# A change to a kernel

A Trainium2 kernel in Tile. Each change is traced through the code before it is run; then its result is given, and at the end why.

## The inputs

From the reference program:

~~~python
D_MODEL = 1024
BATCH = 1
SEQ = 512
DEPTH = 1
N_HEADS = 8
HEAD_DIM = 64
D_ATT = N_HEADS * HEAD_DIM
IDX_HEADS = 8
IDX_DIM = 32
TOPK_MAX = 256
Q_BLOCK = 128
D_RNN = 1024
RNN_BLOCKS = 16
RNN_BW = D_RNN // RNN_BLOCKS
CONV_W = 4
LRU_C = 8.0
D_FF = 2816
EPS = 1e-6
SPLITS = (D_ATT, HEAD_DIM, HEAD_DIM, IDX_HEADS * IDX_DIM, IDX_DIM, IDX_HEADS,
          D_RNN, D_RNN, D_MODEL, D_MODEL)
N_IN = sum(SPLITS)
kernel_name = "hybrid_dsa_rglru_macaron"
_drawn_inputs = setup_inputs
def setup_inputs(seed: int = 0) -> dict:
    key = jax.random.key(seed)
    ks = jax.random.split(key, 24)
    f32 = jnp.float32
    def w(k, shape, fan_in):
        return jax.random.normal(k, shape, f32) * (fan_in ** -0.5)
    def gain(k, shape):
        return 1.0 + 0.01 * jax.random.normal(k, shape, f32)
    u = jax.random.uniform(ks[13], (DEPTH, D_RNN), f32, minval=0.9, maxval=0.999)
    a0 = u ** (1.0 / LRU_C)
    lam = jnp.log(a0) - jnp.log1p(-a0)
    return {
        "x": jax.random.normal(ks[0], (BATCH, SEQ, D_MODEL), f32),
        "ffn1_norm": gain(ks[1], (DEPTH, D_MODEL)),
        "ffn1_wg": w(ks[2], (DEPTH, D_MODEL, D_FF), D_MODEL),
        "ffn1_wu": w(ks[3], (DEPTH, D_MODEL, D_FF), D_MODEL),
        "ffn1_wd": w(ks[4], (DEPTH, D_FF, D_MODEL), D_FF),
        "mix_norm": gain(ks[5], (DEPTH, D_MODEL)),
        "w_in": w(ks[6], (DEPTH, D_MODEL, N_IN), D_MODEL),
        "conv_w": w(ks[7], (DEPTH, CONV_W, D_RNN), CONV_W),
        "conv_b": 0.01 * jax.random.normal(ks[8], (DEPTH, D_RNN), f32),
        "rg_wa": w(ks[9], (DEPTH, RNN_BLOCKS, RNN_BW, RNN_BW), RNN_BW),
        "rg_ba": 0.01 * jax.random.normal(ks[10], (DEPTH, D_RNN), f32),
        "rg_wx": w(ks[11], (DEPTH, RNN_BLOCKS, RNN_BW, RNN_BW), RNN_BW),
        "rg_bx": 0.01 * jax.random.normal(ks[12], (DEPTH, D_RNN), f32),
        "rg_lam": lam,
        "w_att_proj": w(ks[14], (DEPTH, D_ATT, D_MODEL), D_ATT),
        "w_rnn_proj": w(ks[15], (DEPTH, D_RNN, D_MODEL), D_RNN),
        "w_out": w(ks[16], (DEPTH, D_MODEL, D_MODEL), D_MODEL),
        "ffn2_norm": gain(ks[17], (DEPTH, D_MODEL)),
        "ffn2_wg": w(ks[18], (DEPTH, D_MODEL, D_FF), D_MODEL),
        "ffn2_wu": w(ks[19], (DEPTH, D_MODEL, D_FF), D_MODEL),
        "ffn2_wd": w(ks[20], (DEPTH, D_FF, D_MODEL), D_FF),
        "final_norm": gain(ks[21], (D_MODEL,)),
    }
def setup_inputs(seed=0):
    import zlib
    import numpy as np
    out = dict(_drawn_inputs(seed))
    spreads = {}
    factors = {'ffn1_norm': 8.0,
     'mix_norm': 7.183,
     'conv_b': 12.101,
     'rg_ba': 64.0,
     'rg_bx': 64.0,
     'ffn2_norm': 55.463,
     'final_norm': 30.109}
    for name, (base, spread) in spreads.items():
        noise = np.random.default_rng([zlib.crc32(name.encode()), seed]).standard_normal(out[name].shape)
        drawn = base * np.exp(spread * noise) if base else spread * noise
        out[name] = __import__('jax').numpy.asarray(drawn.astype(out[name].dtype))
    for name, factor in factors.items():
        out[name] = (out[name] * factor).astype(out[name].dtype)
    return out
~~~

## The kernel

This version passes the check below. Parts that the changes do not touch are left out, as marked.

~~~python
from contextlib import ExitStack
import numpy as np
import concourse.bass as bass
import concourse.tile as tile
from concourse import mybir
from concourse._compat import with_exitstack
from concourse.masks import make_identity
F32 = mybir.dt.float32
F32R = mybir.dt.float32r
AF = mybir.ActivationFunctionType
ALU = mybir.AluOpType
P = 128
S = 512
D = 1024
KD = D // P
DFF = 2816
KF = DFF // P
NH = 8
HD = 64
TOPK = 128
QB = 128
NQ = S // QB
EPS = 1e-6
NEG = -3.0e38
TAKEN = -3.4e38
SPLIT = -3.2e38
ENGINES = {mybir.EngineType.PE, mybir.EngineType.DVE, mybir.EngineType.Activation, mybir.EngineType.Pool, mybir.EngineType.SP}
CHUNKS = ((0, 7), (7, 14), (14, 22))
EARLY, LATE, SLACK, HEADS = 0.3, 1.0, 1.5, 4
AHEAD = 3
SLACKI = 2.5
GROUP = 2
AS = 3
SLOTS = 60
RAWS = 3
QLAG = 10.0
WARM = 8
HS = S // 2
LEAD = 4
APART = 10
DIRECT = 4
ORDER = """
# ... lines 43 to 47 left out
V_CW, V_CB, V_BA, V_BX, V_LAM = 32, 64, 72, 80, 88
NV = 96
class Plan:
    HOP = {"PE": 0.2, "DVE": 0.12, "ACT": 0.12, "POOL": 0.15, "SP": 0.0, "DMA": 0.0}
    SAME = 0.08
    def __init__(self):
        self.clear()
    def clear(self):
        self.time = dict.fromkeys(("PE", "DVE", "ACT", "POOL", "SP", "DMA"), 0.0)
        self.ready, self.read, self.writer, self.table = {}, {}, {}, None
        self.live = {}
    def rewind(self):
        self.time = dict.fromkeys(self.time, 0.0)
        self.ready, self.read, self.writer = {}, {}, {}
    def seen(self, name, by):
        writer = self.writer.get(name)
        if writer is None:
            return -1.0
        return self.ready[name] + ((0.0 if by == "PE" else self.SAME) if writer == by else self.HOP[writer])
    def engine(self, which, engine):
        return Planned(self, which, engine)
    def add(self, which, cost, outs, ins):
        start = self.time[which]
        for i in ins:
            start = max(start, self.seen(i.name, which))
        for o in outs:
            start = max(start, self.ready.get(o.name, -1.0), self.read.get(o.name, -1.0))
        end = self.time[which] = start + cost
        for i in ins:
            self.read[i.name] = max(end, self.read.get(i.name, 0.0))
        for o in outs:
            self.ready[o.name], self.writer[o.name] = end, which
    def copy(self, out, src):
        size = int(np.prod(out.shape)) * 4
        self.add("SP", 0.65, (), (src,))
        if out.shape[0] == P:
            for n in (self.ready, self.read):
                self.time["SP"] = max(self.time["SP"], n.get(out.name, 0.0))
        self.time["DMA"] = max(self.time["DMA"], self.time["SP"]) + size / 3.4e5
        self.writer[out.name] = "DMA"
        self.ready[out.name] = self.read[src.name] = self.time["DMA"] + (3.0 if out.shape[0] == P else QLAG)
    def take(self, tag, tile):
        self.live.setdefault(tag, {})[tile.name] = False
        return tile
    def drop(self, *tiles):
        for held in self.live.values():
            for t in tiles:
                if t.name in held:
                    held[t.name] = True
    def free(self, tag, bufs):
        held, now = self.live.setdefault(tag, {}), self.time["PE"]
        for n in [n for n, dropped in held.items() if dropped and self.read.get(n, 0.0) + 0.2 < now]:
            del held[n]
        return bufs - len(held)
class Planned:
    TABLES = {"Exp": "exp", "Tanh": "exp", "Silu": "silu", "Sqrt": "sqrt", "Sigmoid": "sigmoid"}
    def __init__(self, plan, which, engine):
        self.plan, self.which, self.engine = plan, which, engine
# ... lines 106 to 130 left out
    def dma_start(self, out, src, **kw):
        self.plan.copy(out, src)
        return self.engine.dma_start(out, src, **kw)
    def __getattr__(self, name):
        call = getattr(self.engine, name)
        def emit(*args, **kw):
            given = list(args) + list(kw.values())
            aps = [a for a in given if hasattr(a, "space")]
            outs = aps[:1] + ([kw["accum_out"]] if "accum_out" in kw else [])
            if name == "tensor_tensor_reduce":
                outs.append(args[-1])
            self.plan.add(self.which, self.cost(name, aps, given, "accum_out" in kw), outs, aps[1:])
            return call(*args, **kw)
        return emit
@with_exitstack
def hybrid_kernel(ctx, tc, xt, vec, w1u, w1d, wm, wki, wrg, watt, wrnn, wout, w2u, w2d, both):
# ... lines 147 to 150 left out
    V, A = plan.engine("DVE", nc.vector), plan.engine("ACT", nc.scalar)
    G, T = plan.engine("POOL", nc.gpsimd), plan.engine("PE", nc.tensor)
    Q = plan.engine("SP", nc.sync)
    const = ctx.enter_context(tc.tile_pool(name="const", bufs=1))
    resid = ctx.enter_context(tc.tile_pool(name="resid", bufs=1))
    big = ctx.enter_context(tc.tile_pool(name="big", bufs=SLOTS))
    ptp = ctx.enter_context(tc.tile_pool(name="ptp", bufs=1))
    raw = ctx.enter_context(tc.tile_pool(name="raw", bufs=RAWS))
    wsp = ctx.enter_context(tc.tile_pool(name="wsp", bufs=3))
    tmp = ctx.enter_context(tc.tile_pool(name="tmp", bufs=4))
    patt = ctx.enter_context(tc.tile_pool(name="patt", bufs=3))
    small = ctx.enter_context(tc.tile_pool(name="small", bufs=4))
    psp = ctx.enter_context(tc.tile_pool(name="psp", bufs=4, space=bass.MemoryType.PSUM))
# ... lines 164 to 166 left out
    def nm(s):
        cnt[0] += 1
        return f"{s}_{cnt[0]}"
    def slot(dt=F32, name="s"):
        return plan.take("slot", big.tile([P, S], dt, tag="slot", name=nm(name)))
    def work(name="t", cols=S):
        return plan.take("tmp", tmp.tile([P, cols], F32, tag="tmp", name=nm(name)))
    def awork(name="a"):
        return patt.tile([P, S], F32, tag="att", name=nm(name))
    def psum(tag="mm"):
        return psp.tile([P, S], F32, tag=tag, name=nm(tag))
    def psaux():
        return psum("aux")
    vt = const.tile([P, NV], F32, name="vt")
    x = [resid.tile([P, S], F32, name=f"x{k}") for k in range(KD)]
    ident = const.tile([P, P], F32, name="ident")
    mean = const.tile([P, P], F32, name="mean")
    epst = const.tile([P, 1], F32, name="epst")
    acc = resid.tile([P, S], F32, name="acc")
    rstd = resid.tile([P, S], F32, name="rstd")
    def col(base, k):
        return vt[:, base + k:base + k + 1]
    WMAX = KD * P
    def wtiles(cols):
        r = raw.tile([P, WMAX], F32, tag="raw", name=nm("wr"))[:, :cols]
        h = wsp.tile([P, WMAX], F32R, tag="wh", name=nm("wh"))[:, :cols]
        l = wsp.tile([P, WMAX], F32R, tag="wl", name=nm("wl"))[:, :cols]
        return r, h, l
    def wsplit(r, h, l):
        A.activation(h, r, AF.Copy)
        V.tensor_sub(l, r, f(h))
    def wload(src, cols):
        r, h, l = wtiles(cols)
        Q.dma_start(r, src)
        wsplit(r, h, l)
        return h, l
    def mm3(ps, w, c, y, start, stop):
        h, l = w
        yh, yl = y
        T.matmul(ps, h[:, c], yh, start=start, stop=False)
        T.matmul(ps, h[:, c], yl, start=False, stop=False)
        T.matmul(ps, l[:, c], yh, start=False, stop=stop)
    def gemm(ps, w, ys, ks, first=True, last=True, m=P, since=0, upto=None):
        n = len(ks)
        for i, k in list(enumerate(ks))[since:upto]:
            mm3(ps, w, slice(i * m, (i + 1) * m), ys[k], first and i == 0, last and i == n - 1)
    def split(src, h, l):
        A.activation(h, src, AF.Copy)
        V.tensor_sub(l, src, f(h))
    def square(k, sq, E):
        if E is A:
            A.activation(sq, x[k], AF.Square)
        else:
            E.tensor_mul(sq, x[k], x[k])
    def norm_sum(k):
        if k == 0:
            square(k, acc, A)
        else:
            sq = work("sq")
            square(k, sq, A)
            V.tensor_add(acc, acc, sq)
            plan.drop(sq)
    def norm_tile(k, g, sums=True):
        if sums:
            norm_sum(k)
        yh, yl = slot(F32R, "yh"), slot(F32R, "yl")
        A.activation(yh, x[k], AF.Copy, scale=col(g, k))
        V.scalar_tensor_tensor(yl, x[k], col(g, k), f(yh), op0=ALU.mult, op1=ALU.subtract)
        return yh, yl
    def waits(which, *tiles, aux=0, att=0, slots=0, key=None, mm=0, tmps=0):
        return which, tiles, aux, att, slots, key, mm, tmps
    def norm_steps(*sums, blocks=range(NQ)):
        pc, n = psaux(), len(blocks)
        for i, a in enumerate(sums):
            if i:
                yield waits("PE", a)
            for j, b in enumerate(blocks):
                T.matmul(pc[:, j * QB:(j + 1) * QB], a[:, b * QB:(b + 1) * QB], mean, start=i + j == 0,
                         stop=i == len(sums) - 1 and j == n - 1)
        yield waits("ACT", pc)
        sd = small.tile([P, NQ], F32, tag="st", name=nm("sd"))[:, :n]
        A.activation(sd, pc.rearrange("p (b c) -> p b c", c=QB)[:, :n, 0], AF.Sqrt, bias=epst)
        yield waits("DVE", sd)
        rs = small.tile([P, NQ], F32, tag="m8", name=nm("rs"))[:, :n]
        V.reciprocal(rs, sd)
        yield waits("PE", rs)
        pb = psaux()[:, :n * QB]
        for j in range(n):
            T.transpose(pb[:, j * QB:(j + 1) * QB], rs[:, j:j + 1].to_broadcast([P, P]), ident)
        yield waits("ACT", pb)
        A.activation(rstd[:, blocks[0] * QB:(blocks[-1] + 1) * QB], pb, AF.Copy)
    def norm_rest(steps):
        for _ in steps:
            pass
    lo, hi = slice(0, HS), slice(HS, S)
    def moving_operands(g):
        moving.update((n, []) for n in ("n11", "b21", "t2", "t1", "r", "q", "n22"))
        held = []
        for k in ("pth", "ptl"):
            t = ptp.tile([P, NQ * S], F32R, tag=k, name=nm("cm"))
            held.extend(t[:, i * S:(i + 1) * S] for i in range(NQ))
        def rounded(name, src, sign=1.0):
            o = held.pop(0) if len(held) else slot(F32R, "cm")
            moving[name].append(o)
            A.activation(o[:, lo], src, AF.Copy, scale=sign)
            return o, src
        def moved(name, src, soon=False):
            o, _ = rounded(name, src)
            if soon:
                V.tensor_sub(o[:, hi], src, f(o[:, lo]))
                return
            A.activation(o[:, hi], src, AF.Copy, scale=-1.0)
            G.dma_start(o[:, hi], src, accum_op=ALU.add)
        def negated(o, src):
            V.scalar_tensor_tensor(o[:, hi], src, -1.0, f(o[:, lo]), op0=ALU.mult, op1=ALU.subtract)
# ... lines 282 to 304 left out
    def ffn_act(pg, pu):
        tg, tu = work("tg"), slot(F32, "h")
        V.tensor_mul(tg, pg, rstd)
        A.activation(tg, tg, AF.Silu)
        V.tensor_mul(tu, pu, rstd)
        V.tensor_mul(tu, tu, tg)
        return tu
    def ffn_up(y, wu, n0, hs, g, waiting=(), given=()):
        H = KD // 2 * P
        f0 = n0 + DIRECT
        count = KF - f0
        ws = []
        direct = [(n, j) for n in range(n0, f0) for j in range(2)]
        raws, split_, sums, gates = list(given), [], [], []
        def fetch():
            if len(raws) < len(direct):
                r = raw.tile([P, WMAX], F32, tag="raw", name=nm("wr"))
                Q.dma_start(r, wu[direct[len(raws)]])
                raws.append(r)
        def prepare_direct():
            r = raws[len(split_)]
            h, l = (wsp.tile([P, WMAX], F32R, tag=t, name=nm(t)) for t in ("wh", "wl"))
            split_.append((h, l))
            A.activation(h, r, AF.Copy)
            yield
            V.tensor_sub(l, r, f(h))
        def results_direct(d):
            n, j = direct[d]
            if j == 0:
                gates.append(work("tg"))
                V.tensor_mul(gates[-1], sums[d], rstd)
                A.activation(gates[-1], gates[-1], AF.Silu)
                yield
            else:
# ... lines 339 to 341 left out
                V.tensor_mul(h, h, gates.pop())
                hs.append(h)
        def together(*steps):
            steps = list(steps)
            while steps:
                for i in list(steps):
                    try:
                        next(i)
                    except StopIteration:
                        steps.remove(i)
        class W:
            pass
        def load(w):
# ... lines 355 to 357 left out
            o.x = raw.tile([P, WMAX], F32, tag="raw", name=nm("wr"))
# ... lines 359 to 363 left out
            Q.dma_start(o.a22, v[:, H:])
            ws.append(o)
            yield
            G.dma_start(o.s1, v[:, H:], accum_op=ALU.add)
# ... lines 368 to 375 left out
        def prepare(i):
            p, w = stream[i]
            o = ws[w]
            if i % 2 == 0:
                units.append([wsp.tile([P, WMAX], F32R, tag=t, name=nm(t)) for t in ("wh", "wl")])
# ... lines 381 to 389 left out
        def products(i):
            p, w = stream[i]
            o = ws[w]
            if p == 1:
                o.beta = psum("mm")
            elif p == 2:
                o.p2 = psum("aux")
            elif p == 5:
                o.gamma = psum("aux")
            acc_ = {2: lambda: o.p2, 5: lambda: o.gamma, 3: lambda: o.gamma}.get(p, lambda: o.beta)()[:, lo]
            h, l = (t[:, i % 2 * H:(i % 2 + 1) * H] for t in units[i // 2])
            starts, opens = p in (1, 2, 5), dict(skip_group_check=p not in (1, 2, 5))
            for j in range(KD // 2):
                c = slice(j * P, (j + 1) * P)
                m = moving[{1: "n11", 2: "b21", 6: "t2", 5: "t1", 7: "r", 4: "q", 3: "n22"}[p]][j]
                T.matmul(acc_, h[:, c], m[:, lo], start=starts and j == 0, stop=False, **opens)
                T.matmul(acc_, h[:, c], m[:, hi], start=False, stop=False, **opens)
                T.matmul(acc_, l[:, c], m[:, lo], start=False, stop=j == KD // 2 - 1, **opens)
        def results(i):
            p, w = stream[i]
            o = ws[w]
            if p == 1:
                o.t1, o.t2 = (work("tg"), work("tg")) if o.j == 0 else (awork("tu"), awork("tu"))
                A.activation(o.t1[:, lo], o.beta[:, lo], AF.Copy)
            elif p == 2:
# ... lines 415 to 417 left out
            elif p == 7:
                A.activation(o.t2[:, hi], o.beta[:, lo], AF.Copy)
                V.tensor_add(o.t2[:, hi], o.gamma[:, lo], o.t2[:, hi])
                if o.j:
                    o.h2 = slot(F32, "h")
                    V.tensor_mul(o.h2[:, hi], o.t2[:, hi], ws[w - 1].t2[:, hi])
                else:
                    A.activation(o.t2[:, hi], o.t2[:, hi], AF.Silu)
            elif p == 4:
                if o.j:
                    V.tensor_mul(o.h2[:, lo], o.beta[:, lo], ws[w - 1].t2[:, lo])
                else:
                    A.activation(o.t2[:, lo], o.beta[:, lo], AF.Silu)
            elif p == 3:
                V.scalar_tensor_tensor(o.t1[:, hi], o.gamma[:, lo], -1.0, o.t1[:, hi], op0=ALU.mult, op1=ALU.subtract)
                if o.j:
                    o.h1 = slot(F32, "h")
                    V.tensor_mul(o.h1, o.t1, ws[w - 1].t1)
                    hs.extend((o.h1, o.h2))
                else:
                    A.activation(o.t1, o.t1, AF.Silu)
        with tc.manual_schedule(engines=ENGINES):
# ... lines 440 to 443 left out
            for d, (n, j) in enumerate(direct):
                sums.append(psum(("aux", "mm")[n % 2]))
                if d == 1:
                    norm_rest(norm)
                    hs.extend(ffn_act(*p) for p in waiting)
                gemm(sums[d], split_[d], y, range(KD), last=False, upto=KD // 2)
                steps = [results_direct(d - 1)] if d else []
                if d + 2 < len(direct):
# ... lines 452 to 460 left out
                if d in (4, 6):
                    load_ = load(len(ws))
                if d >= 4:
                    next(load_, None)
# ... lines 465 to 471 left out
            for i in range(len(stream)):
# ... lines 473 to 479 left out
                else:
                    halve(hs, f0 + i + LEAD - len(stream))
                if i % 14 == 12 and i // 14 < f0:
                    halve(hs, i // 14)
                if i % 7 == 1 and len(ws) < count:
                    load_ = load(len(ws))
                next(load_, None)
            results(len(stream) - 1)
    def halve(hs, n):
        if type(hs[n]) is not tuple:
            hh, hl = slot(F32R, "hh"), slot(F32R, "hl")
            split(hs[n], hh, hl)
            hs[n] = hh, hl
    def ffn_down(hs, wd, done, tiles=KD):
        for n in range(tiles):
            po = psum(("mm", "aux")[n % 2])
            if n == 0:
                ws = [wload(wd[n, :, a * P:b * P], (b - a) * P) for a, b in CHUNKS[:2]]
                for k in range(CHUNKS[0][1]):
                    halve(hs, k)
                for i, (a, b) in enumerate(CHUNKS):
                    gemm(po, ws[i], hs, range(a, b), first=a == 0, last=b == KF)
                    if i == 0:
                        a, b = CHUNKS[2]
                        for k in range(CHUNKS[1][0], CHUNKS[1][1]):
                            halve(hs, k)
                        ws.append(wload(wd[n, :, a * P:b * P], (b - a) * P))
                        for k in range(a, b):
                            halve(hs, k)
            else:
                for a, b in CHUNKS:
                    w = wload(wd[n, :, a * P:b * P], (b - a) * P)
                    gemm(po, w, hs, range(a, b), first=a == 0, last=b == KF)
            V.scalar_tensor_tensor(x[n], po, 0.5, x[n], op0=ALU.mult, op1=ALU.add)
            done(n)
    V.memset(mean, 1.0 / D)
# ... lines 516 to 518 left out
    for _ in range(WARM):
        T.matmul(idle_ps[:, :P], mean, mean, start=True, stop=True)
    WS = [wtiles(KD * P) for _ in range(3)]
    WP = [psum() for _ in range(3)]
# ... lines 523 to 525 left out
    warm = small.tile([P, 1], F32, tag="st", name="warm")
    A.activation(warm, epst, AF.Silu)
    CH = 2
    for k in range(KD):
        if k:
            Q.dma_start(x[k], xt[k])
        if k % CH == 0:
            c = slice(k * P, (k + CH) * P)
            for i in range(3):
                Q.dma_start(WS[i][0][:, c], wsrc[i][:, c])
    AH = [ptp.tile([P, NQ * S], F32, tag=k, name=nm("ahead")) for k in ("pth", "ptl")]
    AH = [t[:, i * WMAX:(i + 1) * WMAX] for t in AH for i in range(2)]
    for r, src in zip(AH, (w1u[1, 1], w1u[2, 0], w1u[2, 1], w1u[3, 0])):
        Q.dma_start(r, src)
    def given(r):
        h, l = (wsp.tile([P, WMAX], F32R, tag=t, name=nm(t)) for t in ("wh", "wl"))
        wsplit(r, h, l)
        return h, l
    y = []
    for k in range(KD):
        y.append(norm_tile(k, V_G1, False))
        if k % CH == 0:
            c = slice(k * P, (k + CH) * P)
            for r, h, l in WS:
                wsplit(r[:, c], h[:, c], l[:, c])
        for i in range(3):
            mm3(WP[i], WS[i][1:], slice(k * P, (k + 1) * P), y[k], k == 0, k == KD - 1)
    pu, w = psum(), given(AH[0])
    for k in range(KD):
        norm_sum(k)
    gemm(pu, w, y, range(KD))
    hs = []
    ffn_up(y, w1u, 2, hs, V_G1, ((WP[0], WP[1]), (WP[2], pu)), AH[1:])
    zt = slot(F32, "zt")
    z, e, s_, s2 = (zt[:, 8 * i:8 * i + 8] for i in range(4))
    cc = const.tile([P, 8], F32, name="cc")
# ... lines 562 to 578 left out
    y = []
    ffn_down(hs, w1d, lambda n: y.append(norm_tile(n, V_GM)))
    rgw = {}
    def gate_weights(t):
        yield waits("PE", slots=2)
        r, w = slot(F32, "gr")[:, :2 * P], slot(F32R, "gw")
        h, l = w[:, :2 * P], w[:, 2 * P:]
        Q.dma_start(r, wrg[t])
        yield waits("ACT", r)
        A.activation(h, r, AF.Copy)
        yield waits("DVE", h)
        V.tensor_sub(l, r, f(h))
        plan.drop(r)
        rgw[t] = h, l
# ... lines 593 to 597 left out
    def aux():
        return plan.take("aux", psaux())
    def main():
        return plan.take("mm", psum())
    def att(name):
        return plan.take("att", awork(name))
    def due(item, slack=None):
        if item[0] is None:
            return True
        which, tiles, na, nt, ns, key, nm, nw = item[0]
        now = plan.time["PE"]
# ... lines 609 to 619 left out
    def advance(items, item):
        try:
            item[0] = next(item[1])
            return True
        except StopIteration:
            items.remove(item)
            return False
    found = []
    def masks():
# ... lines 629 to 635 left out
        for n in range(len(steps) + 4):
# ... lines 637 to 665 left out
            if n < len(steps):
# ... lines 667 to 669 left out
                pl = pls[qb, h] = aux()
                T.matmul(pl[:, :nk], QI[h][:, qb * QB:(qb + 1) * QB], KI[:, :nk], start=True, stop=True)
                if n == len(steps) - 1:
                    plan.drop(KI)
                    ready.add("index")
    def top_keys():
        for _ in range(1, NQ):
# ... lines 677 to 681 left out
            for r in range(TOPK // 8):
                m8 = small.tile([P, 8], F32, tag="m8", name=nm("m8"))
# ... lines 684 to 689 left out
    def head(qb, half, j, out, before):
        am = AM[qb]
        nk = (qb + 1) * QB
        nw = max(nk, 2 * QB)
        qs = slice(qb * QB, (qb + 1) * QB)
        h = half * 4 + j
        KH, KL = KV
        vvv = VV[0].rearrange("p (b c) -> p b c", c=P)
        yield waits("PE", QS[h], KL, aux=1)
        sc = aux()
        T.matmul(sc[:, :nw], QS[h][:, qs], KH[:, :nw], start=True, stop=False)
        T.matmul(sc[:, :nw], QS[h][:, qs], KL[:, :nw], start=False, stop=True)
        yield waits("DVE", sc, am, att=1)
        pm = att("pm")
        st = small.tile([P, 4], F32, tag="st", name=nm("st"))
# ... lines 705 to 725 left out
        if not out:
            out["n"] = 0
            for k in ("pth", "ptl"):
                out[k] = ptp.tile([P, NQ * S], F32R, tag=k, name=nm(k)).rearrange("p (b c) -> p b c", c=S)
        pth, ptl = out["pth"], out["ptl"]
        c = slice(j * QB, (j + 1) * QB)
        p3 = pt[:, :nk].rearrange("p (b c) -> p b c", c=QB)
        A.activation(pth[:, :qb + 1, c], p3, AF.Copy)
# ... lines 734 to 739 left out
        yield waits("PE", ptl, aux=1)
        po = aux()
        for b in range(qb + 1):
            T.matmul(po, vvv[:, b, :], pth[:, b, :], start=b == 0, stop=False)
            T.matmul(po, vvv[:, b, :], ptl[:, b, :], start=False, stop=b == qb)
        if qb == NQ - 1 and half:
            plan.drop(VV[0])
        yield waits("ACT", po, att=1)
        ready.add((qb, half))
        lo = att("lo")
        A.activation(lo[0:64, :], po[64:128, :], AF.Copy)
        yield waits("DVE", lo)
        v4 = lambda ap: ap[0:64, :].rearrange("p (r s c) -> p r s c", r=2, s=2)
        for r in range(2):
            for s in range(2):
                V.tensor_add(ATT[half * 2 + r][s * 64:(s + 1) * 64, qs], v4(po)[:, r, s, :], v4(lo)[:, r, s, :])
        plan.drop(po, lo)
    todo = [(qb, half, j) for qb in range(NQ) for half in range(2) for j in range(4)]
    outs = {}
    active = [[None, masks(), 0, SLACKI]]
    def tick():
        for item in list(follow):
            while due(item) and advance(follow, item):
                pass
        moved = True
        while moved:
            moved = False
# ... lines 767 to 775 left out
    def idle():
        plan.time["PE"] += 3 * S / 2.4e3
        idles.append(1)
        assert len(idles) < 500, [(i[0], i[1]) for i in follow + active]
        tick()
    idles = []
    jobs, lasts = [], {}
    def dense(src, n, ys, then, m=P):
        jobs.append((src, n, ys, then, m))
    def run_jobs():
        raws, ws, begun = [], [], []
        def fetch():
            if len(raws) < len(jobs):
                src, n, _, _, m = jobs[len(raws)][:5]
                t = wtiles(KD * P)
                Q.dma_start(t[0][:, :n * m], src)
                raws.append(t)
        def begin():
            if len(begun) < len(jobs):
                n, m = jobs[len(begun)][1], jobs[len(begun)][4]
                r, h, l = raws[len(begun)]
                if m == P:
                    A.activation(h[:, :n * P], r[:, :n * P], AF.Copy)
                else:
                    v = lambda t, w: t[:, :n * w].rearrange("p (k c) -> p k c", c=w)
                    rv, hv = v(r, m), v(h, P)
                    A.activation(hv[:, :, 0:m], rv, AF.Copy)
                    A.activation(hv[:, :, m:64], rv[:, :, 0:64 - m], AF.Copy)
                begun.append((r, h, l))
        def prepare():
            if len(ws) < len(begun):
                n, m = jobs[len(ws)][1], jobs[len(ws)][4]
                r, h, l = begun[len(ws)]
                if m == P:
                    V.tensor_sub(l[:, :n * P], r[:, :n * P], f(h[:, :n * P]))
                else:
                    v = lambda t, w: t[:, :n * w].rearrange("p (k c) -> p k c", c=w)
                    rv, hv = v(r, m), v(h, P)
                    V.tensor_sub(hv[:, :, 64:64 + m], rv, f(hv[:, :, 0:m]))
                ws.append((h, l))
        for n in range(RAWS):
            fetch()
# ... lines 818 to 823 left out
        for i, (src, n, ys, then, m, *starts) in enumerate(jobs):
# ... lines 825 to 828 left out
            for k in range(n):
                if m == P:
                    mm3(ps, ws[i], slice(k * P, (k + 1) * P), ys[k], k == 0, k == n - 1)
                else:
                    if k:
                        T.matmul(ps[:m, :], ws[i][0][:, k * P:k * P + m], ys[k][1], start=False, stop=False)
                    T.matmul(ps[:64 + m, :], ws[i][0][:, k * P:k * P + 64 + m], ys[k][0], start=k == 0, stop=k == n - 1)
                    if not k:
                        T.matmul(ps[:m, :], ws[i][0][:, k * P:k * P + m], ys[k][1], start=False, stop=False)
                if k == 1:
                    begin()
# ... lines 840 to 842 left out
                if k == n - 1:
                    ws[i] = None
                    for pair in lasts.get(i, ()):
                        plan.drop(*pair)
# ... lines 847 to 850 left out
    wi = const.tile([P, NQ * 8], F32, name="wi")
    KI = slot(F32R, "KI")
    QI = []
    for k in ("pth", "ptl"):
        q = ptp.tile([P, NQ * S], F32R, tag=k, name=nm("QI"))
        QI.extend(q[:, j * S:(j + 1) * S] for j in range(4))
    KV, VV, QS = [], [], []
    gates, ATT, rnn, hrec, RN, SGR, SGA, M, MS, y2 = [], [], [], [], [], [], [], [], [], []
    YN = []
    def index_key(ps):
        yield waits("DVE", rstd, key="norm", tmps=2)
        kw, kl = work("kw"), work("kl")
        V.tensor_mul(kl[:40, :], ps[64:104, :], rstd[64:104, :])
        V.tensor_mul(kw[:40, :], ps[:40, :], rstd[:40, :])
# ... lines 865 to 878 left out
    def index_query(t):
        def then(ps):
            yield waits("DVE", rstd, key="norm", tmps=1)
            qf = work("qf")
            V.tensor_mul(qf, ps, rstd)
            plan.drop(ps)
# ... lines 885 to 899 left out
    def normalize():
# ... lines 901 to 903 left out
        for k in range(KD):
            yield waits("DVE", rstd, tmps=1)
            t = work("yf")
            V.scalar_tensor_tensor(t, x[k], col(V_GM, k), rstd, op0=ALU.mult, op1=ALU.mult)
            yield waits("ACT", t, slots=2)
# ... lines 909 to 914 left out
    def key_value(ps):
        yield waits("DVE", ps, rstd, key="norm", tmps=1)
        kv = work("kv")
        V.tensor_mul(kv, ps, rstd)
        plan.drop(ps)
        yield waits("PE", kv, aux=1, slots=3)
        KH, KL = slot(F32R, "KH"), slot(F32R, "KL")
# ... lines 922 to 924 left out
        for b in range(NQ):
            T.transpose(pv[:, b * 64:(b + 1) * 64], kv[64:128, b * QB:(b + 1) * QB], ident[64:128, 64:128])
        for o in (slice(0, 64), slice(64, 128)):
            A.activation(KH[o, :], kv[0:64, :], AF.Copy)
        yield waits("ACT", pv)
        vvv = VV[0].rearrange("p (b c) -> p b c", c=P)
        pvv = pv[:, :4 * 64].rearrange("p (b c) -> p b c", c=64)
        A.activation(vvv[:, :, 0:64], pvv, AF.Copy)
        for o in (slice(0, 64), slice(64, 128)):
            V.tensor_sub(KL[o, :], kv[0:64, :], f(KH[0:64, :]))
        plan.drop(kv)
# ... lines 936 to 938 left out
    def query(t):
        def then(ps):
            yield waits("ACT", ps, slots=2)
            QS.extend(slot(F32R, "QS") for _ in range(2))
            o = (slice(0, 64), slice(64, 128))
            for j in range(2):
                A.activation(QS[2 * t + j][o[j], :], ps[o[j], :], AF.Copy, scale=-1.0)
# ... lines 946 to 952 left out
                for _ in range(4):
                    ATT.append(slot(F32, "ATT"))
                ready.add("QS")
        return then
    def recurrent(t):
        def then(ps):
            yield waits("ACT", ps, slots=1)
            xc = slot(F32, "xc")
            A.activation(xc, ps, AF.Identity, scale=col(V_CW + 24, t), bias=col(V_CB, t))
            yield waits("DVE", xc)
            for j in range(3):
                V.scalar_tensor_tensor(xc[:, 3 - j:], ps[:, :S - 3 + j], col(V_CW + 8 * j, t), xc[:, 3 - j:],
                                       op0=ALU.mult, op1=ALU.add)
            plan.drop(ps)
            yield waits("ACT", xc, slots=2)
            xh, xl = slot(F32R, "xh"), slot(F32R, "xl")
            A.activation(xh, xc, AF.Copy)
            yield waits("DVE", xh)
            V.tensor_sub(xl, xc, f(xh))
            while t not in rgw:
                yield waits("SP")
            yield waits("PE", xl, rgw[t][1], mm=2)
            w, pgs = rgw.pop(t), []
            for b in range(2):
                pgs.append(main())
                mm3(pgs[b], w, slice(b * P, (b + 1) * P), (xh, xl), True, True)
            plan.drop(w[0], xh, xl)
            yield waits("ACT", *pgs, slots=2)
            r, i = slot(F32, "r"), slot(F32, "i")
            A.activation(i, pgs[1], AF.Tanh, scale=0.5, bias=hb[:, t:t + 1])
            fn = AF.Identity if t % GROUP < GROUP - 1 else AF.Sigmoid
            A.activation(r, pgs[0], fn, bias=col(V_BA, t))
            plan.drop(*pgs)
            yield waits("DVE", i)
            V.scalar_tensor_tensor(i, i, 1.0, xc, op0=ALU.add, op1=ALU.mult)
            plan.drop(xc)
            gates.append((t, r, i))
            if t % GROUP < GROUP - 1:
                return
            group = gates[:]
            gates.clear()
            for _, r, _ in group[:-1]:
                A.activation(r, r, AF.Sigmoid)
            ths = []
            for t_, r, _ in group:
                yield waits("ACT", r, slots=1, tmps=1)
                c = cc[:, t_:t_ + 1]
                th = slot(F32, "th")
                A.activation(th, r, AF.Tanh, scale=c)
                A.activation(r, r, AF.Exp, scale=c)
                a2 = work("a2")
                A.activation(a2, r, AF.Square)
                yield waits("DVE", a2)
                V.scalar_tensor_tensor(th, a2, 1.0, th, op0=ALU.add, op1=ALU.mult)
                plan.drop(a2)
                ths.append(th)
            yield waits("ACT", th)
            for th in ths:
                A.activation(th, th, AF.Sqrt, scale=-1.0)
            for th, (_, r, i) in zip(ths, group):
                yield waits("DVE", i, th)
                V.scalar_tensor_tensor(i, i, 0.5, th, op0=ALU.mult, op1=ALU.mult)
                V.tensor_tensor_scan(th, r, i, 0.0, ALU.mult, ALU.add)
                plan.drop(r, i)
                hrec.append(th)
        return then
    GK, GC = (2 / np.pi) ** 0.5, 0.044715
    def gelu_gate(t):
        def then(ps):
            yield waits("ACT", ps, slots=1, tmps=1)
            ge, gu = slot(F32, "ge"), work("gu")
            A.activation(gu, ps, AF.Square)
            A.activation(ge, ps, AF.Copy)
            plan.drop(ps)
            yield waits("DVE", ge)
            V.scalar_tensor_tensor(gu, gu, 1 / GC, ge, op0=ALU.add, op1=ALU.mult)
            yield waits("ACT", gu)
            A.activation(gu, gu, AF.Tanh, scale=GK * GC)
            yield waits("DVE", gu)
            V.scalar_tensor_tensor(ge, gu, 1.0, ge, op0=ALU.add, op1=ALU.mult)
            plan.drop(gu)
            while len(hrec) <= t:
                yield waits("SP")
            yield waits("DVE", hrec[t])
            V.scalar_tensor_tensor(ge, ge, 0.5, hrec[t], op0=ALU.mult, op1=ALU.mult)
            plan.drop(hrec[t])
            rnn.append(ge)
            if t < KD - 1:
                return
            for ge in rnn:
                yield waits("ACT", ge, slots=2)
                rh, rl = slot(F32R, "rh"), slot(F32R, "rl")
                A.activation(rh, ge, AF.Copy)
                yield waits("DVE", rh)
                V.tensor_sub(rl, ge, f(rh))
                plan.drop(ge)
                RN.append((rh, rl))
        return then
    def merge_gate(SG, early=False):
        def then(ps):
            yield waits("DVE" if early else "ACT", ps, slots=1, **({"key": "norm"} if early else {}))
            sg = slot(F32, "sg")
            SG.append(sg)
            if early:
                V.tensor_mul(sg, ps, rstd)
                yield waits("ACT", sg)
                A.activation(sg, sg, AF.Tanh, scale=0.5)
            else:
                A.activation(sg, ps, AF.Tanh, scale=0.5)
            plan.drop(ps)
        return then
    def merge_rnn(ps):
        m = SGR.pop(0)
        yield waits("DVE", m)
        V.scalar_tensor_tensor(m, m, 1.0, ps, op0=ALU.add, op1=ALU.mult)
        plan.drop(ps)
        M.append(m)
        if len(M) == KD:
            for r in RN:
                plan.drop(*r)
    def merge_att(ps):
        sg = SGA.pop(0)
        yield waits("DVE", sg)
        V.scalar_tensor_tensor(sg, sg, 1.0, ps, op0=ALU.add, op1=ALU.mult)
        plan.drop(ps)
        m = M.pop(0)
        V.tensor_add(sg, sg, m)
        plan.drop(m)
        yield waits("ACT", sg, slots=2)
        mh, ml = slot(F32R, "mh"), slot(F32R, "ml")
        A.activation(mh, sg, AF.Copy)
        yield waits("DVE", mh)
        V.tensor_sub(ml, sg, f(mh))
        plan.drop(sg)
        MS.append((mh, ml))
    def output(t):
        def then(ps):
            V.scalar_tensor_tensor(x[t], ps, 0.5, x[t], op0=ALU.mult, op1=ALU.add)
            plan.drop(ps)
            yield waits("ACT", x[t], slots=2, tmps=1)
            y2.append(norm_tile(t, V_G2))
        return then
    class Late:
        def __init__(self, got):
            self.got = got
        def __getitem__(self, k):
            while len(self.got()) <= k:
                idle()
            return self.got()[k]
    AT = []
    def split_attention():
        while active or todo:
            yield waits("SP")
        for at in ATT:
            yield waits("ACT", at, slots=2)
            h, l = slot(F32R, "ath"), slot(F32R, "atl")
            A.activation(h, at, AF.Copy)
            yield waits("DVE", h)
            V.tensor_sub(l, at, f(h))
            plan.drop(at)
            AT.append((h, l))
    yn = Late(lambda: YN)
    kinds = {
        "i": lambda t: (wm[5 + t], KD, y, index_query(t)),
        "k": lambda t: (wki, KD, y, index_key, 40),
        "v": lambda t: (wm[4], KD, y, key_value),
        "e": lambda t: (wm[31 + t], KD, y, merge_gate(SGR, True)),
        "q": lambda t: (wm[t], KD, yn, query(t)),
        "x": lambda t: (wm[7 + t], KD, yn, recurrent(t)),
        "g": lambda t: (wm[15 + t], KD, yn, gelu_gate(t)),
        "r": lambda t: (wm[31 + t], KD, yn, merge_gate(SGR)),
        "a": lambda t: (wm[23 + t], KD, yn, merge_gate(SGA)),
        "R": lambda t: (wrnn[t], KD, Late(lambda: RN), merge_rnn),
        "A": lambda t: (watt[t], 4, Late(lambda: AT), merge_att),
        "O": lambda t: (wout[t], KD, Late(lambda: MS), output(t)),
    }
    order = ORDER.split()
    for job in order:
        dense(*kinds[job[0]](int(job[1:])))
    order = dict((job, n) for n, job in enumerate(order))
    jobs[0] += (normalize,)
    jobs[order["R1"]] += (split_attention,)
    for t in range(KD):
        jobs[max(0, order[f"x{t}"] - AHEAD)] += (lambda t=t: gate_weights(t),)
    lasts[max(n for job, n in order.items() if job[0] in "ikve")] = y
    lasts[max(n for job, n in order.items() if job[0] in "qxgra")] = YN
    with tc.manual_schedule(engines=ENGINES):
        run_jobs()
    hs = []
    ffn_up(y2, w2u, 0, hs, V_G2)
    def done(n):
        sq = acc if n == 0 else work("sq")
        square(n, sq, A)
        if n:
            V.tensor_add(acc, acc, sq)
        A.activation(x[n], x[n], AF.Copy, scale=col(V_GF, n))
    ffn_down(hs, w2d, done, KD - 1)
    n, e = KD - 1, x[KD - 1]
    po, ws = psum(), []
    for a, b in CHUNKS:
        ws += [(wload(w2d[n, :, a * P:b * P], (b - a) * P), i) for i in range(b - a)]
    for k in range(APART):
        w, i = ws[k]
        mm3(po, w, slice(i * P, (i + 1) * P), hs[k], k == 0, k == APART - 1)
    V.scalar_tensor_tensor(e, po, 0.5, e, op0=ALU.mult, op1=ALU.add)
    last, scaled = work("last"), work("eg")
    steps = norm_steps(acc, last, blocks=(0, 1))
    next(steps)
    pc = psaux()
    for j in range(2):
        T.matmul(pc[:, j * QB:(j + 1) * QB], acc[:, (2 + j) * QB:(3 + j) * QB], mean, start=j == 0, stop=False)
    pos = [psum()[:, :HS] for _ in range(2)]
    def products(h, a, b):
        for k in range(a, b):
            w, i = ws[k]
            mm3(pos[h], w, slice(i * P, (i + 1) * P), [t[:, (lo, hi)[h]] for t in hs[k]], k == APART, k == KF - 1)
    def squares(c, ps):
        V.scalar_tensor_tensor(e[:, c], ps, 0.5, e[:, c], op0=ALU.mult, op1=ALU.add)
        V.tensor_mul(last[:, c], e[:, c], e[:, c])
    def finish(k):
        if k % 2 or k == 0:
            o.append(slot(F32, "o"))
        oc = o[-1].rearrange("p (k c) -> p k c", k=2)
        dst = oc[:, 1 - k % 2, :]
        if k < KD - 1:
            V.tensor_mul(dst, x[k][:, lo], rstd[:, lo])
        else:
            V.scalar_tensor_tensor(dst, x[k][:, lo], col(V_GF, k), rstd[:, lo], op0=ALU.mult, op1=ALU.mult)
        if k in (0, KD - 1):
            Q.dma_start(out[k], dst)
        elif k % 2 == 0:
            Q.dma_start(out[k - 1:k + 1].rearrange("k p c -> p k c"), oc)
    turned = {}
    def turn(k, j, src):
        if k % 4 == 0:
            turned[j, k // 4] = psum(("mm", "aux")[j == 1 and k == 4])
        T.transpose(turned[j, k // 4][:, k % 4 * QB:(k % 4 + 1) * QB], src[:, (2 + j) * QB:(3 + j) * QB], ident)
    o = []
    with tc.manual_schedule(engines=ENGINES):
        products(0, APART, KF)
    if True:
        squares(lo, pos[0])
        products(1, APART, APART + 3)
        for _ in range(3):
            next(steps)
        products(1, APART + 3, APART + 5)
        norm_rest(steps)
        products(1, APART + 5, KF)
        for k in range(KD - 3):
            finish(k)
        squares(hi, pos[1])
        A.activation(scaled[:, hi], e[:, hi], AF.Copy, scale=col(V_GF, n))
        for k, j in [(k, j) for j in range(2) for k in range(KD - 1)]:
            if (k, j) == (3, 1):
                for i in range(2):
                    T.matmul(pc[:, i * QB:(i + 1) * QB], last[:, (2 + i) * QB:(3 + i) * QB], mean, start=False, stop=i == 1)
            turn(k, j, x[k])
        for j in range(2):
            turn(n, j, scaled)
        sd, rs = (small.tile([P, NQ], F32, tag=t, name=nm("sd"))[:, :2] for t in ("st", "m8"))
        A.activation(sd, pc.rearrange("p (b c) -> p b c", c=QB)[:, :2, 0], AF.Sqrt, bias=epst)
        V.reciprocal(rs, sd)
        ot = [slot(F32, "ot") for _ in range(4)]
        for j in range(2):
            V.tensor_scalar(ot[2 * j], turned[j, 0], rs[:, j:j + 1], None, op0=ALU.mult)
            A.activation(ot[2 * j + 1], turned[j, 1], AF.Copy, scale=rs[:, j:j + 1])
            for i in range(2):
                Q.dma_start(turned_out[j, :, i * S:(i + 1) * S], ot[2 * j + i])
        for k in range(KD - 3, KD):
            finish(k)
def _tiles(w, kt, m=P):
    k, n = w.shape
    return w.reshape(kt, P, n // m, m).transpose(2, 1, 0, 3).reshape(n // m, P, kt * m)
def _cols(v):
    return v.reshape(-1, KD, P).transpose(2, 0, 1).reshape(P, -1)
def _layout(i):
    up = lambda g, u: np.stack([_tiles(g[0], KD), _tiles(u[0], KD)], axis=1)
    down = lambda d: _tiles(d[0], KF)
    w = i["w_in"][0]
    rg = np.zeros((KD, 2, 64, 2, 2, 64), np.float32)
    for n, g in enumerate(("rg_wa", "rg_wx")):
        for b in range(2):
            rg[:, b, :, n, b] = i[g][0].reshape(KD, 2, 64, 64)[:, b]
    rg = rg.reshape(KD, P, 2 * P)
    vec = np.concatenate(
        [_cols(i[n]) for n in ("ffn1_norm", "mix_norm", "ffn2_norm", "final_norm")]
        + [_cols(i["conv_w"][0]), _cols(i["conv_b"][0]), _cols(i["rg_ba"][0]), _cols(i["rg_bx"][0]), _cols(i["rg_lam"][0])], axis=1)
    return {
        "xt": i["x"][0].T.reshape(KD, P, S),
        "vec": vec,
        "w1u": up(i["ffn1_wg"], i["ffn1_wu"]),
        "w1d": down(i["ffn1_wd"]),
        "wm": _tiles(np.concatenate([w[:, :896], w[:, 936:]], axis=1), KD),
        "wki": _tiles(w[:, 896:936], KD, 40)[0],
        "wrg": rg,
        "watt": _tiles(i["w_att_proj"][0], 4),
        "wrnn": _tiles(i["w_rnn_proj"][0], KD),
        "wout": _tiles(i["w_out"][0], KD),
        "w2u": up(i["ffn2_wg"], i["ffn2_wu"]),
        "w2d": down(i["ffn2_wd"]),
    }
def kernel(**inputs):
    import concourse.bacc as bacc
    from concourse.bass_utils import run_bass_kernel_spmd as run
    arrays = {k: np.ascontiguousarray(v) for k, v in _layout({k: np.asarray(v) for k, v in inputs.items()}).items()}
    nc = bacc.Bacc("TRN2", target_bir_lowering=False, num_devices=1)
    args = [nc.dram_tensor(k, v.shape, mybir.dt.from_np(v.dtype), kind="ExternalInput").ap() for k, v in arrays.items()]
    args.append(nc.dram_tensor("out", (2, D * S // 2), F32, kind="ExternalOutput").ap())
    with tile.TileContext(nc) as tc:
        hybrid_kernel(tc, *args)
    r = run(nc, [arrays], core_ids=[0])
    first, second = r.results[0]["out"].reshape(2, D * S // 2)
    return np.concatenate([first.reshape(D, HS).T, second.reshape(HS, D)])[None]
~~~

## The check

Each version is built for the chip and then run in the instruction-level simulator with its race detector on. The run must end, and the outputs must be finite and agree with the reference within bounds. A version can fail by a data race, a semaphore race, a deadlock, NaN or inf, wrong values, a read of memory that it has not written, or a refusal by the build. The simulator fills memory that was never written with NaN and refuses most reads of bytes that still belong to an earlier tile. Tile gives a tile its slot at its first write; tiles of one tag take their slots in the order in which the code first writes them, while other ready work may be reordered; a deadlock over slots is found when the kernel is built.

## Change 1, to the kernel above

~~~diff
--- before.py
+++ after.py
@@ -1150,10 +1150,10 @@
     n, e = KD - 1, x[KD - 1]
     po, ws = psum(), []
     for a, b in CHUNKS:
-        ws += [(wload(w2d[n, :, a * P:b * P], (b - a) * P), i) for i in range(b - a)]
-    for k in range(APART):
-        w, i = ws[k]
-        mm3(po, w, slice(i * P, (i + 1) * P), hs[k], k == 0, k == APART - 1)
+        w = wload(w2d[n, :, a * P:b * P], (b - a) * P)
+        ws += [(w, i) for i in range(b - a)]
+        for k in range(a, min(b, APART)):
+            mm3(po, w, slice((k - a) * P, (k - a + 1) * P), hs[k], k == 0, k == APART - 1)
     V.scalar_tensor_tensor(e, po, 0.5, e, op0=ALU.mult, op1=ALU.add)
     last, scaled = work("last"), work("eg")
     steps = norm_steps(acc, last, blocks=(0, 1))
@@ -1190,7 +1190,6 @@
     o = []
     with tc.manual_schedule(engines=ENGINES):
         products(0, APART, KF)
-    if True:
         squares(lo, pos[0])
         products(1, APART, APART + 3)
         for _ in range(3):
~~~

### Trace

1. Inventory of the diff.
   - Hunk 1: the tail loads of `w2d[7]` (tags `raw`, `wh`, `wl`) alternate with the first ten `mm3` calls into `po` (tag `mm`). The name `i` is no longer bound by that loop; the slice becomes `(k - a) * P`.
   - Hunk 2: `if True:` goes, so everything from `squares(lo, pos[0])` to the last `finish` falls under `tc.manual_schedule`. It touches PSUM tags `mm` and `aux` (4 banks each), tags `slot`, `st` and `m8`, tiles `last`, `scaled` and `rstd`, and the output DMAs.

2. Does hunk 1 compute the same products? CHUNKS are (0,7), (7,14), (14,22) and APART is 10.
   - First trip: k = 0..6, slices 0..6.
   - Second: `range(7, 10)`, slices 0..2.
   - Third: `range(14, 10)` is empty.
   - Start falls at k=0 and stop at k=9. The old `ws[k]` carried i = 0..6 then 0..2, so the operands match.
   - `ws` still has 7+7+8 = 22 entries, and `products` indexes 10..21.

3. Could the weight slots run out? `wsp` has 3 slots per tag, and three chunks live until `products(1, APART + 5, KF)`. Nothing later in the tail calls `wload` or `wtiles`. Each chunk's slot was last read by `ffn_down` matmuls issued earlier. `raw` also has 3, freed after each `V.tensor_sub`. No new tile waits on a later reader.

4. Are the names still bound? `w`, `a`, `b` and `k` are rebound, while `n = KD - 1` survives for `col(V_GF, n)` and `turn(n, j, scaled)`. `products` unpacks its own `w, i`; the later `i` loops bind theirs. `hs[k]` is a tuple for all 22, since `ffn_down` at n=0 halves 0..6, 7..13 and 14..21.

5. Does a fixed order in hunk 2 make an engine wait for something behind it? The printed order was followed.
   - PE runs products(0); DVE runs `squares(lo)`, writing `last[:, lo]`; PE runs products(1) for k=10..12.
   - `steps` was paused at `waits("PE", a)` after the `acc` matmuls. First `next`: matmuls reading `last` blocks 0 and 1, both in lo. Second: ACT Sqrt. Third: DVE reciprocal.
   - `norm_rest` transposes `rs` into `pb` and copies to `rstd[:, 0:256]`. Then `finish(0..4)` reads `rstd[:, lo]`.
   - Every reader follows its writer in the text, so the data waits point backward only.

6. Do the later parts also point backward? `squares(hi)` follows products(1) to k=21. It writes `e[:, hi]` and `last[:, hi]` before ACT writes `scaled[:, hi]`. The (3,1) matmuls read `last` blocks 2 and 3. `turn(n, j, scaled)` reads columns 256..511, exactly those written. Sqrt, reciprocal, then the `ot` writes follow. SP takes finishes 0..4, the four `ot` halves, then 5..7; each source is emitted before its DMA.

7. Do the PSUM slots close in this order? Tag `mm` gives `po`, `pos[0]`, `pos[1]`, then turned (0,0), (0,1), (1,0). `po` is last read by the stt before the block, `pos[0]` by `squares(lo)` and `pos[1]` by `squares(hi)`, all before the first `turn`. Three live tiles fit four banks. Tag `aux` gives the generator's `pc`, the outer `pc`, `pb`, then turned (1,1): four tiles, with earlier `ffn_down` aux tiles already read by DVE.

8. Could the outer `pc` accumulation be damaged? Its j=0 matmul starts the bank; j=1 goes to clear columns with start False. The final matmuls, with start False, add to the same columns. Transposes in between write other live tiles, hence other banks, so their clearing stays away from `pc`. Sqrt on ACT reads `pc` after the stop at i=1.

9. SBUF slots: `hs` holds 44 of 60 `slot` buffers. `o` appends at k=0,1,3,5,7 (five) and `ot` adds four, so 53 even if none is returned. `tmp` has 4: `last`, `scaled` and already consumed squares or gates. `sd` and `rs` take `st` and `m8`, 4 each, whose earlier holders have been read.

10. Does the wider block remove a wait? `if True:` emitted nothing. Under manual order the text's order replaces a chosen one, while Tile still tracks the dependencies; the same construct wraps `run_jobs`. DVE read-after-write pairs such as stt then `tensor_mul` on `e` need a semaphore, per the Trainium skill on VectorE, and Tile generates these. Partly left-out code (`head`, `load`, `prepare` and others) ends before the tail and is not judged.

11. Weighing: no operand, shape or value changes. The riskiest new point is the turned tiles taking banks in fixed PE order; `squares(hi, pos[1])` standing before the first `turn` closes it. No fault was found; the forecast is a pass, with a small residue for the builder's slot handling at the block's edge.

Verdict before the run: it passes the check (chance of passing: 91 in 100).

### Result

The version passed the check.

## Why change 1 passed

A near version deadlocked:

~~~text
DeadlockException: Deadlock detected!
Tile wh_1910_10865 (needed by I-10868, InstActivation from kernel.py::143) is waiting for a slot of tag 'wh' of pool 'wsp' (bufs=3); all of that tag's slots are held by wh_1901_10847, wh_1904_10853, wh_1907_10859.
Tile wr_1918_10882 (needed by I-10885, InstDMACopy from kernel.py::133) is waiting for a slot of tag 'raw' of pool 'raw' (bufs=3); all of that tag's slots are held by wr_1909_10864, wr_1912_10870, wr_1915_10876.
If the tiles on a line above must be live at the same time, raise bufs= for their tag or give some of them another tag.
  line 1260, in kernel: with tile.TileContext(nc) as tc:
~~~

From that version to this one:

~~~diff
--- before.py
+++ after.py
@@ -1151,10 +1151,10 @@
     po, ws = psum(), []
     for a, b in CHUNKS:
-        ws += [(wload(w2d[n, :, a * P:b * P], (b - a) * P), i) for i in range(b - a)]
-    for k in range(APART):
-        w, i = ws[k]
-        mm3(po, w, slice(i * P, (i + 1) * P), hs[k], k == 0, k == APART - 1)
+        w = wload(w2d[n, :, a * P:b * P], (b - a) * P)
+        ws += [(w, i) for i in range(b - a)]
+        for k in range(a, min(b, APART)):
+            mm3(po, w, slice((k - a) * P, (k - a + 1) * P), hs[k], k == 0, k == APART - 1)
     V.scalar_tensor_tensor(e, po, 0.5, e, op0=ALU.mult, op1=ALU.add)
-    last, scaled = slot(F32,"last"), slot(F32,"eg")
+    last, scaled = work("last"), work("eg")
     steps = norm_steps(acc, last, blocks=(0, 1))
     next(steps)
~~~

The easiest break is the `wsp` pool, which has three buffers per tag. In the version before, `[(wload(...), i) for i in range(b - a)]` evaluates `wload` for every `i`. That makes 7 + 7 + 8 = 22 tile sets, one per `k`. The new `w = wload(...)` runs once per chunk, so three sets fill three slots and `[(w, i) for i in range(b - a)]` shares each set.

The wider manual block makes this matter. PE must finish `products(0, APART, KF)` before any `products(1, ...)`, and both read `ws[10]` to `ws[21]`. With one set per `k`, three sets stay held for `products(1)`, while `products(0)` needs a fourth.

The near version has those 22 loads and the wide block. Its message fits: `wh_1910_10865` waits while `wh_1901_10847`, `wh_1904_10853` and `wh_1907_10859` hold the tag. Names three apart mean back-to-back `wload` calls, likely for k = 10, 11, 12 with 13 waiting. The `raw` line follows: the waiting InstActivation is likely the split that reads `wr_1909_10864`, a holder.

The rule, slots held until the last reader, comes from the message and code. The kernel before the change also made 22 loads, but its `products(1, ...)` stood outside the manual block, likely leaving Tile free to issue it earlier. The `slot` to `work` edit touches no tag in the message.

On a chip. No chip run of this version is shown, and a pass in the simulator leaves that open.

The trace in hindsight. The forecast was right. Step 3 decided it, with three sets against three slots and no later `wload`. Its "three chunks live until `products(1, APART + 5, KF)`" is false, though harmlessly: chunk (0, 7) is last read into `po` at k=6, chunk (7, 14) by `products(1, APART + 3, APART + 5)` at k=13, and only chunk (14, 22) lives that long. The trace never saw that the old comprehension loaded 22 times, so it did not notice that hunk 1 is what makes hunk 2 safe.

Step 11 is false in "The riskiest new point is the turned tiles taking banks in fixed PE order": the near run shows the risk is tag `wh` of `wsp`, 22 sets against three slots, and the closing line is `w = wload(...)` outside the comprehension.

The pass settles, for the build and simulator, the doubts of steps 5 to 10 on order, banks and slots. Step 10 set left-out code aside without guessing.

To carry over. When a manual schedule is widened over two passes that read the same tiles, count how often the load call really runs, including inside a comprehension, and compare the sets held between the passes with the pool's `bufs`.
